# A change to a kernel

A Trainium2 kernel in raw Bass. Each change is traced through the code before it is run; then its result is given, and at the end why.

## The inputs

From the reference program:

~~~python
D_MODEL = 1024
BATCH = 1
SEQ = 512
DEPTH = 2
DEC_BATCH = 1
DEC_SEQ = 1024
PAST_LEN = 128
GRID_W = 64
BLOCK = 128
HEAD_DIM = 64
CONV_DIM = D_MODEL // 2
CONV_WIDTH = 31
WIN_HEADS = (D_MODEL // 2) // HEAD_DIM
WIN_KV_HEADS = 2
WINDOW = 128
ROT_DIM_B = HEAD_DIM // 4
ROPE_THETA_B = 500000.0
AX_HEADS = D_MODEL // HEAD_DIM
AX_KV_HEADS = 4
ROPE_THETA_C = 10000.0
N_EXPERTS = 16
D_EXPERT = D_MODEL
CAPACITY_FACTOR = 2
ALPHA = (2 * DEPTH) ** 0.25
BETA = (8 * DEPTH) ** -0.25
N_EVEN = (DEPTH + 1) // 2
N_ODD = DEPTH // 2
AB_Q = WIN_HEADS * HEAD_DIM
AB_KV = WIN_KV_HEADS * HEAD_DIM
AB_IN = 2 * CONV_DIM + AB_Q + 2 * AB_KV
C_Q = AX_HEADS * HEAD_DIM
C_KV = AX_KV_HEADS * HEAD_DIM
C_IN = C_Q + 2 * C_KV
LN_EPS = 1e-5
RMS_EPS = 1e-6
kernel_name = 'hybrid_conv_window_axial_ec_encoder'
_drawn_inputs = setup_inputs
def setup_inputs(seed: int = 0) -> dict:
    key = jax.random.key(seed)
    ks = jax.random.split(key, 24)
    nrm = jax.random.normal
    f32 = jnp.float32
    d = D_MODEL
    return {
        'x_prompt': nrm(ks[0], (BATCH, SEQ, d), f32),
        'x_sample': nrm(ks[1], (DEC_BATCH, DEC_SEQ, d), f32),
        'ab_w_in': nrm(ks[2], (N_EVEN, d, AB_IN), f32) * d ** -0.5,
        'ab_conv_w': nrm(ks[3], (N_EVEN, CONV_WIDTH, CONV_DIM), f32) * CONV_WIDTH ** -0.5,
        'ab_conv_b': nrm(ks[4], (N_EVEN, CONV_DIM), f32) * 0.02,
        'ab_conv_ln_g': 1.0 + 0.02 * nrm(ks[5], (N_EVEN, CONV_DIM), f32),
        'ab_conv_ln_b': 0.02 * nrm(ks[6], (N_EVEN, CONV_DIM), f32),
        'ab_sink': nrm(ks[7], (N_EVEN, WIN_HEADS), f32),
        'ab_w_out': nrm(ks[8], (N_EVEN, CONV_DIM + AB_Q, d), f32) * (CONV_DIM + AB_Q) ** -0.5 * BETA,
        'c_w_in': nrm(ks[9], (N_ODD, d, C_IN), f32) * d ** -0.5,
        'c_q_norm': 1.0 + 0.02 * nrm(ks[10], (N_ODD, HEAD_DIM), f32),
        'c_k_norm': 1.0 + 0.02 * nrm(ks[11], (N_ODD, HEAD_DIM), f32),
        'c_w_out': nrm(ks[12], (N_ODD, C_Q, d), f32) * C_Q ** -0.5 * BETA,
        'ln1_g': 1.0 + 0.02 * nrm(ks[13], (DEPTH, d), f32),
        'ln1_b': 0.02 * nrm(ks[14], (DEPTH, d), f32),
        'moe_router': nrm(ks[15], (DEPTH, d, N_EXPERTS), f32) * d ** -0.5,
        'moe_w_gate': nrm(ks[16], (DEPTH, N_EXPERTS, d, D_EXPERT), f32) * d ** -0.5,
        'moe_w_up': nrm(ks[17], (DEPTH, N_EXPERTS, d, D_EXPERT), f32) * d ** -0.5,
        'moe_w_down': nrm(ks[18], (DEPTH, N_EXPERTS, D_EXPERT, d), f32) * D_EXPERT ** -0.5 * BETA,
        'ln2_g': 1.0 + 0.02 * nrm(ks[19], (DEPTH, d), f32),
        'ln2_b': 0.02 * nrm(ks[20], (DEPTH, d), f32),
    }
def setup_inputs(seed=0):
    import zlib
    import numpy as np
    out = dict(_drawn_inputs(seed))
    spreads = {}
    factors = {'ab_conv_b': 8.0,
     'ab_conv_ln_g': 8.0,
     'ab_conv_ln_b': 8.0,
     'ab_sink': 45.566,
     'c_q_norm': 8.0,
     'c_k_norm': 8.0}
    for name, (base, spread) in spreads.items():
        noise = np.random.default_rng([zlib.crc32(name.encode()), seed]).standard_normal(out[name].shape)
        drawn = base * np.exp(spread * noise) if base else spread * noise
        out[name] = __import__('jax').numpy.asarray(drawn.astype(out[name].dtype))
    for name, factor in factors.items():
        out[name] = (out[name] * factor).astype(out[name].dtype)
    return out
~~~

## The kernel

This version passes the check below. Parts that the changes do not touch are left out, as marked.

~~~python
from contextlib import ExitStack, contextmanager
import numpy as np
import concourse.bass as bass
from concourse import mybir
P = 128
D = 1024
KD = D // P
SEQ = (512, 1024)
GROUP_TILES = tuple(s // P for s in SEQ)
GROUP_FIRST = (0, GROUP_TILES[0])
TILES = sum(GROUP_TILES)
TOK = TILES * P
HALF = 512
DEPTH = 2
DH = 64
CONV = 512
CT = CONV // P
TAPS = 31
WIN_H, WIN_KV = 8, 2
WIN_Q, WIN_KVD = WIN_H * DH, WIN_KV * DH
AB_IN = 2 * CONV + WIN_Q + 2 * WIN_KVD
ROT = DH // 4
# ... lines 23 to 26 left out
EXPERTS = 16
CAP = tuple(2 * s // EXPERTS for s in SEQ)
SLOTS = sum(CAP)
ALPHA = (2 * DEPTH) ** 0.25
SCALE = DH ** -0.5
LN_EPS = 1e-5
RMS_EPS = 1e-6
# ... lines 34 to 39 stand in the diff
ALU = mybir.AluOpType
ACT = mybir.ActivationFunctionType
AX = mybir.AxisListType
class Steps:
    def __init__(self, eng, sem):
        self.eng, self.sem, self.base, self.here = eng, sem, 0, 0
    def add(self, instruction):
        instruction.then_inc(self.sem, 1)
        self.here += 1
        return self.base + self.here
    def settle(self):
        self.eng.wait_ge(self.sem, self.base + self.here)
    def link(self, instruction):
        self.add(instruction)
        self.settle()
    @contextmanager
    def loop(self, turns, each):
        start = self.base + self.here
        with self.eng.Fori(0, turns) as i:
            self.base, self.here = start + i * each, 0
            yield i
            assert self.here == each, (self.here, each)
        self.base, self.here = start + turns * each, 0
class Tile:
    def __init__(self, i, n):
        self.t, self.pair, self.slot = i * 2 + n, i + n // 2, n % 2
        self.i, self.n = i, n
    def next(self, by=1):
        return Tile(self.i, self.n + by)
def tile_steps(loop, step):
    step(Tile(0, 0), True, True, False, False)
    step(Tile(0, 1), True, True, True, False)
    with loop as i:
        step(Tile(i, 2), True, True, True, True)
        step(Tile(i, 3), True, True, True, True)
    step(Tile(0, TILES - 2), True, True, True, True)
    step(Tile(0, TILES - 1), True, False, True, True)
    step(Tile(0, TILES), False, False, True, True)
    step(Tile(0, TILES + 1), False, False, False, True)
class Core:
    def __init__(self, nc):
        self.nc, self.count, self.stack, self.sems = nc, 0, None, None
# ... lines 82 to 91 left out
    def sb(self, name, shape, dt=F32):
        self.count += 1
        return self.stack.enter_context(self.nc.sbuf_tensor(f"{name}_{self.count}", shape, dt))
# ... lines 95 to 97 left out
    def sem(self, name):
        self.count += 1
        self.sems.append(self.nc.alloc_semaphore(f"{name}_{self.count}"))
        return self.sems[-1]
    def block(self):
        return self.nc.Block()
def next_address(nc):
    return -(-nc.sbuf_base // 32) * 32
def row_broadcast(vector, parts=P):
    return vector.rearrange("(o n) -> o n", o=1).to_broadcast([parts, vector.shape[0]])
def layer_norm_rows(nc, steps, row, out, stats, mv, gain, shift, var_ready, rstd_ready, tile):
# ... lines 109 to 115 left out
    steps.eng.wait_ge(rstd_ready, tile + 1)
# ... lines 117 to 127 left out
def tap(nc, conv, glu, taps, conv_b, ct, at, part):
    order = tap_order()
    step, one = order[at] - TAPS // 2, slice(ct, ct + 1)
    lo, hi = tap_reach(part, step)
    weight = taps[:, one, order[at]:order[at] + 1]
    if at == 0:
        return nc.vector.tensor_scalar(conv[:, one, lo:hi], glu[:, one, lo:hi], weight, conv_b[:, one], ALU.mult, ALU.add)
    return nc.vector.scalar_tensor_tensor(conv[:, one, lo:hi], glu[:, one, lo + step:hi + step], weight, conv[:, one, lo:hi], ALU.mult, ALU.add)
PROMPT_PART = (0, SEQ[0])
FIRST_PART = (SEQ[0], SEQ[0] + HALF - 16)
# ... lines 138 to 144 stand in the diff
    STEP_TAPS = 24
    CHUNK = AB_IN - UG
    with c.stage():
        wh, wl = c.sb("w_high", [P, KD, AB_IN], F32R), c.sb("w_low", [P, KD, AB_IN], F32R)
# ... lines 149 to 159 stand in the diff
        xl = nc.alloc_sbuf_tensor_at("x_low", [P, 2, D], F32R, offset=half_cat + 16 * D)
        raw_qkv = nc.alloc_sbuf_tensor_at("raw_qkv", [P, KD, CHUNK], F32, offset=under_cat)
        raw_ug = nc.alloc_sbuf_tensor_at("raw_ug", [P, 6, UG], F32, offset=under_cat)
        conv = cat[:, 0:CT, :]
        xT_ps, ug_ps, qkv_ps, q_ps, g_ps = c.ps("xT_ps", 1024), c.ps("ug_ps", 1024), c.ps("qkv_ps", 1024), c.ps("q_ps", WIN_Q), c.ps("g_ps", CONV)
        ident_in, taps_in, x_in = c.sem("ident_in"), c.sem("taps_in"), [c.sem("x_in0"), c.sem("x_in1")]
        qkv_in, ug_in = [c.sem(f"qkv_in{k}") for k in range(KD)], [c.sem(f"ug_in{k}") for k in range(KD)]
        qkv_high, qkv_low, ug_high, ug_low = (c.sem(n) for n in ("qkv_high", "qkv_low", "ug_high", "ug_low"))
        xT_done, xh_ready, xl_ready, qkv_done, copied, rotated, qkT_done, qT_ready, k_ready, q_stored = (
            c.sem(n) for n in ("xT_done", "xh_ready", "xl_ready", "qkv_done", "copied", "rotated", "qkT_done", "qT_ready", "k_ready", "q_stored"))
        ug_done, sig_ready, gl_ready, gT_done, glu_ready, dve, tapped, cleared = (
            c.sem(n) for n in ("ug_done", "sig_ready", "gl_ready", "gT_done", "glu_ready", "dve", "tapped", "cleared"))
        kv_cols, ug_cols = slice(UG, AB_IN), slice(0, UG)
        prompt = [(ct, at, PROMPT_PART) for at in range(TAPS) for ct in range(CT)]
        first = [(ct, at, FIRST_PART) for at in range(SOON_TAPS) for ct in range(CT)]
        todo = prompt + first
        with c.block() as block:
            @block.sync
            def _(sp):
                def load(t):
                    sp.dma_start(x[:, t % 2, :], m["x"][t * P:(t + 1) * P, :]).then_inc(x_in[t % 2], 16)
                    sp.dma_start(rope[:, t % 2, :], m["rope_b"][t * P:(t + 1) * P, :]).then_inc(x_in[t % 2], 16)
# ... lines 182 to 187 left out
                sp.dma_start(taps[:], m["conv_w"]).then_inc(taps_in, 16)
                sp.dma_start(conv_b[:], m["conv_b"]).then_inc(taps_in, 16)
# ... lines 190 to 204 left out
            def _(pe):
# ... lines 206 to 219 left out
                def product(t, out, at, parts, arrived):
                    for k in range(KD):
                        if t == 0:
                            pe.wait_ge(arrived, k + 1)
                        cols = slice(k * P, (k + 1) * P)
# ... lines 225 to 253 left out
            def _(act):
# ... lines 255 to 301 left out
            def _(v):
                s = Steps(v, dve)
                done = [0]
# ... lines 305 to 354 left out
def window_and_taps(c, m, keys, values, glu, cat, taps, conv_b, early):
# ... lines 356 to 361 left out
    with c.stage():
# ... lines 363 to 368 left out
        still = c.sb("still", [P, 1])
# ... lines 370 to 381 left out
        with c.block() as block:
            @block.sync
            def _(sp):
# ... lines 385 to 396 left out
            def _(pe):
                pe.wait_ge(loaded, 32)
                def qk(n):
# ... lines 400 to 404 left out
                    for j in range(2):
                        for kv in range(WIN_KV):
                            rows, h = slice(DH * kv, DH * (kv + 1)), 2 * kv + j
# ... lines 408 to 437 left out
            def _(v):
                s = Steps(v, dve)
                done = [0]
# ... lines 441 to 489 left out
            def _(act):
# ... lines 491 to 520 left out
def norm_channels(c, m, acc, cat):
    nc = c.nc
    with c.stage():
# ... lines 524 to 533 left out
        with c.block() as block:
            @block.sync
            def _(sp):
# ... lines 537 to 539 left out
            def _(pool):
# ... lines 541 to 543 left out
            def _(v):
# ... lines 545 to 559 left out
            def _(pe):
# ... lines 561 to 579 left out
            def _(act):
# ... lines 581 to 590 left out
                for n in range(chunks):
                    part = acc[:, :, n * HALF:(n + 1) * HALF]
                    act.wait_ge(normed, CT * (n + 1))
                    for ct in range(CT):
                        nc.scalar.activation(cat[:, ct, n * HALF:(n + 1) * HALF], part[:, ct, :], ACT.Silu,
                                             bias=par[:, 1, ct:ct + 1], scale=par[:, 0, ct:ct + 1]).then_inc(cat_done, 1)
def out_weight_rows(m, layer, k):
    w_out = m["ab_w_out"][0] if layer == 0 else m["c_w_out"][0]
    heads = [2 * k + side if layer == 0 and k < CT else k // 4 * 8 + side * 4 + k % 4 for side in range(2)]
# ... lines 600 to 606 stand in the diff
        raw = c.sb("w_raw", [P, 2, D]) if EARLY < KD else None
        wh = c.sb("w_high", [P, KD, D], F32R)
        wl = spare[:, 0:KD * D].rearrange("p (k n) -> p k n", k=KD)
        wr = c.sb("router", [P, KD, EXPERTS])
        ident = c.sb("ident", [P, P])
        gain, shift = c.sb("gain", [P, D]), c.sb("shift", [P, D])
        ah, al = (spare[:, (KD + 2 * n) * D:(KD + 2 * n + 2) * D].rearrange("p (u k n) -> p u k n", u=2, k=KD) for n in range(2))
        x = c.sb("x", [P, 2, D])
        row = c.sb("row", [P, D])
        stats, mv = c.sb("stats", [P, 12]), c.sb("mv", [P, 4])
        half = c.sb("minus_half", [P, 1])
        x1, ax1 = c.sb("x1", [P, 2, D]), c.sb("ax1", [P, 2, D])
        xT = c.sb("xT", [P, D])
        late = [] if EARLY == KD else [raw[:, 0, :], raw[:, 1, :], x1[:, 0, :], x1[:, 1, :], ax1[:, 0, :], ax1[:, 1, :], row[:], xT[:]]
        def raw_weight(k):
            return early[k] if k < EARLY else late[k - EARLY]
        def as_raw(k, view):
            return view if k >= EARLY else view.rearrange("p (j n) -> p j n", n=early[k].shape[2])
        prob, pr = c.sb("prob", [P, EXPERTS]), c.sb("prob_stats", [P, 4])
        y_ps, t_ps = [c.ps("y_ps0", D), c.ps("y_ps1", D)], c.ps("t_ps", D)
        r_ps, rT_ps = c.ps("r_ps", HALF), c.ps("rT_ps", HALF)
        tables_in, w_in, a_in = c.sem("tables_in"), [c.sem(f"w_in{k}") for k in range(KD)], [c.sem("a_in0"), c.sem("a_in1")]
        w_high, w_low, a_high, a_low = c.sem("w_high"), c.sem("w_low"), c.sem("a_high"), c.sem("a_low")
# ... lines 630 to 641 stand in the diff
                load(Tile(0, 0))
                sp.dma_start(ident[:], m["ident"]).then_inc(tables_in, 16)
                sp.dma_start(gain[:], row_broadcast(m["ln1_g"][layer])).then_inc(tables_in, 16)
# ... lines 645 to 655 stand in the diff
                pool.wait_ge(const, 1)
                with pool.Fori(0, TILES // 2) as i:
                    for u in range(2):
                        t = i * 2 + u
# ... lines 660 to 662 left out
            def _(pe):
                def products(at, h, arriving):
                    if h == 0:
                        pe.wait_ge(a_low, at.t + 1)
                        pe.wait_ge(res_done, at.t + 1)
                    cols = slice(h * HALF, (h + 1) * HALF)
# ... lines 669 to 676 left out
                def step(at, product, following, normed, routed):
                    before, old = at.next(-1), at.next(-2)
                    if product:
                        products(at, 0, not normed)
                    if routed:
                        pe.wait_ge(xT_ready, old.t + 1)
                        pe.wait_ge(prob_ready, old.t + 1)
                        for k in range(KD):
                            last = nc.tensor.matmul(r_ps[:, 0:EXPERTS], xT[:, k * P:(k + 1) * P], wr[:, k, :],
                                                    start=(k == 0), stop=(k == KD - 1))
                        last.then_inc(r_done, 1)
                    if product:
                        products(at, 1, False)
                    if normed:
                        pe.wait_ge(tables_in, 64)
                        pe.wait_ge(x1_ready, before.t + 1)
                        for k in range(KD):
                            last = nc.tensor.transpose(t_ps[:, k * P:(k + 1) * P], x1[:, before.slot, k * P:(k + 1) * P], ident[:])
                        last.then_inc(xT_done, 1)
                    if routed:
# ... lines 697 to 709 stand in the diff
                        v.wait_ge(y_done, new.t + 3)
                        v.wait_ge(a_in[new.slot], new.pair * 16 + 16)
                        nc.vector.scalar_tensor_tensor(row[:], x[:, new.slot, :], ALPHA, y_ps[new.slot][:], ALU.mult, ALU.add).then_inc(res_done, 1)
                        v.wait_ge(res_done, new.t + 3)
                        v.wait_ge(x1_out[new.slot], new.pair * 32 + 32)
                        v.wait_ge(xT_done, new.t + 1)
                        v.wait_ge(ax_ready, new.t + 1)
# ... lines 717 to 728 stand in the diff
                    v.wait_ge(w_high, k + 1)
                    if k and EARLY:
                        v.wait_ge(w_low, k)
# ... lines 732 to 744 stand in the diff
                        high(at.next())
                    if normed:
# ... lines 747 to 755 stand in the diff
                        nc.scalar.activation(prob[:], r_ps[:, 0:EXPERTS], ACT.Exp, bias=pr[:, 0:1], accum_out=pr[:, 1:2]).then_inc(exp_done, 1)
                    if normed:
                        act.wait_ge(xT_done, new.t + 3)
# ... lines 759 to 765 stand in the diff
                act.sem_inc(aff_ready, 1)
                act.sem_inc(rT_done, 1)
                for u in range(2):
                    act.sem_inc(x1_out[u], 32)
                for k in range(KD):
                    if k >= EARLY:
                        act.wait_ge(w_in[k], 32)
# ... lines 773 to 786 stand in the diff
    CHUNKS, PIECES = 6, 12
    RAW, SPLIT = 4, 4
    GU = KD
    QUADS = KD // 2
    TURN_AFTER = (3, 4, 5, 6)
    PAIRS = EXPERTS // 2
    with c.stage():
# ... lines 794 to 804 stand in the diff
        gsel = c.sb("gsel", [P, 2, 2])
        xs, xp = [c.sb(f"xs{u}", [P, D]) for u in range(2)], [c.sb(f"xp{u}", [P, D]) for u in range(2)]
        xT = c.sb("xT", [P, 2, KD, 2, SLOTS], F32R)
        gate_up, h = c.sb("gate_up", [P, 2, 2, SLOTS]), c.sb("h", [P, 2, SLOTS])
# ... lines 809 to 813 left out
        loaded, zeroed, chosen, listed, padded = (c.sem(n) for n in ("loaded", "zeroed", "chosen", "listed", "padded"))
        w_in = [c.sem(f"w_in{n}") for n in range(RAW)]
        x_in = [c.sem("x_in0"), c.sem("x_in1")]
        gids_ready, sids_ready, high_ready, low_ready, piece_done, turned, xh_ready, xT_ready = (
            c.sem(n) for n in ("gids_ready", "sids_ready", "high_ready", "low_ready", "piece_done", "turned", "xh_ready", "xT_ready"))
# ... lines 819 to 826 stand in the diff
            if n % PIECES < GU:
                at = n % 2 * P
                return slot.rearrange("p (n k f) -> p n k f", n=2, k=KD)[:, :, :, at:at + P]
            return slot.rearrange("p (n k f) -> p n k f", n=2, k=2)[:, n % 2, :, :]
        def split_view(part, n):
            slot = part[:, n % SPLIT, :]
            if n % PIECES < GU:
                return slot.rearrange("p (n k f) -> p n k f", n=2, k=KD)
            return slot.rearrange("p (k f) -> p k f", k=2)
# ... lines 836 to 843 left out
        with c.block() as block:
            @block.sync
            def _(sp):
# ... lines 847 to 864 left out
            def _(pool):
                def hold(at):
                    return pool.tensor_tensor(still[:, at:at + 1], still[:, 0:1], still[:, 0:1], ALU.add)
                def gather(u, picked, freed, at):
# ... lines 869 to 871 left out
                    hold(at)
                    pool.indirect_dma_start(out=xs[u][:], out_offset=None, in_=m["x1"],
                                            in_offset=bass.IndirectOffsetOnAxis(ap=gids[:, u, 0:1], axis=0)).then_inc(x_in[u], 16)
                    pool.indirect_dma_start(out=xp[u][0:PC, :], out_offset=None, in_=m["x1"],
                                            in_offset=bass.IndirectOffsetOnAxis(ap=gids[0:PC, u, 1:2], axis=0)).then_inc(x_in[u], 16)
                pool.sem_inc(turn_done, 2)
                pool.memset(still[:], 0.0).then_inc(zeroed, 1)
                pool.wait_ge(zeroed, 1)
                for u in range(2):
# ... lines 881 to 886 stand in the diff
                        e = i * 2 + u
                        pool.wait_ge(turn_done, e + 2)
                        if not at_last:
# ... lines 890 to 893 left out
                        hold(2)
                        pool.indirect_dma_start(out=m["acc"], out_offset=bass.IndirectOffsetOnAxis(ap=sids[:, u, 0:1], axis=0),
                                                in_=ys, in_offset=None, compute_op=ALU.add).then_inc(added, 16)
                        pool.indirect_dma_start(out=m["acc"], out_offset=bass.IndirectOffsetOnAxis(ap=sids[0:PC, u, 1:2], axis=0),
                                                in_=yp, in_offset=None, compute_op=ALU.add).then_inc(added, 16)
                        pool.wait_ge(added, e * 32 + 32)
                        hold(3).then_inc(turn_done, 1)
                pairs_of(pool, pair)
            @block.tensor
            def _(pe):
                def turn(u, first, q):
                    if q >= 2:
                        pe.wait_ge(xT_ready, first + q - 1)
# ... lines 907 to 914 left out
                pe.wait_ge(chosen, 1)
                nc.tensor.transpose(y_ps[:, 0:R], best[0:R, :], ident[0:R, 0:R])
                nc.tensor.transpose(y_ps[:, P:P + R], wheref[0:R, :], ident[0:R, 0:R]).then_inc(listed, 1)
# ... lines 918 to 921 left out
                def pair(i, at_last):
                    for u in range(2):
# ... lines 924 to 945 left out
                        for n in range(GU, PIECES):
                            pe.wait_ge(low_ready, e * PIECES + n + 1 + 2 * RAW)
                            wh, wl = split_view(high, n), split_view(low, n)
                            for j in range(2):
                                f = (n - GU) * 2 + j
                                pe.wait_ge(h_ready, e * KD + f + 1)
                                first, end = f == 0, f == KD - 1
                                for half in range(2):
                                    cols = slice(half * HALF, (half + 1) * HALF)
# ... lines 955 to 957 left out
                                def both(half):
                                    cols = slice(half * HALF, (half + 1) * HALF)
                                    return nc.tensor.matmul(yp_ps[:, cols], hT[:, f, SC:SC + 2 * PC], wh[:, j, cols], start=first, stop=end)
                                def rest(half):
                                    cols = slice(half * HALF, (half + 1) * HALF)
# ... lines 963 to 978 left out
            def _(act):
# ... lines 980 to 996 left out
                def pair(i, at_last):
                    for u in range(2):
# ... lines 999 to 1017 left out
                        nc.scalar.activation(yl[:], yp_ps[PC:2 * PC, :], ACT.Copy, scale=gsel[PC:2 * PC, u, 1:2]).then_inc(yl_ready, 1)
                        act.wait_ge(turn_done, e + 2)
                        nc.scalar.activation(ys, y_ps[:], ACT.Copy, scale=gsel[:, u, 0:1]).then_inc(ys_ready, 1)
                pairs_of(act, pair)
            @block.vector
            def _(v):
                s = Steps(v, dve)
                def pick_gather(u, e):
                    nc.vector.tensor_copy(gids[:, u, :], picks[:, :, bass.ds(e, 1)].rearrange("p g o -> p (g o)")).then_inc(gids_ready, 1)
                def pick_scatter(u, e):
                    v.wait_ge(turn_done, e + 1)
                    nc.vector.tensor_copy(gsel[:, u, :], gate_cols[:, :, bass.ds(e, 1)].rearrange("p g o -> p (g o)"))
                    nc.vector.tensor_copy(sids[:, u, :], picks[:, :, bass.ds(e, 1)].rearrange("p g o -> p (g o)")).then_inc(sids_ready, 1)
                def split(e, u, n):
                    v.wait_ge(high_ready, e * PIECES + n + 1)
                    at = u * PIECES + n
                    nc.vector.tensor_tensor(split_view(low, at), piece_view(at), split_view(high, at).bitcast(F32), ALU.subtract).then_inc(low_ready, 1)
                def turn(u, first, q):
                    v.wait_ge(xh_ready, first + q + 1)
                    nc.vector.tensor_tensor(xT[:, u, 2 * q:2 * q + 2, 1, :], turned_view(q),
                                            xT[:, u, 2 * q:2 * q + 2, 0, :].bitcast(F32), ALU.subtract).then_inc(xT_ready, 1)
                def rest_of_h(e, n):
# ... lines 1040 to 1042 left out
                    nc.vector.tensor_tensor(hT[:, n, SLOTS + PC:2 * SLOTS], hf[:, 0:SC], hT[:, n, 0:SC].bitcast(F32), ALU.subtract).then_inc(h_ready, 1)
# ... lines 1044 to 1046 left out
                s.add(nc.vector.memset(rows[:], 0))
                s.add(nc.vector.memset(gates[:], 0.0))
                s.add(nc.vector.memset(other, 0.0))
                s.add(nc.vector.memset(otherf, 0.0))
                s.link(nc.vector.memset(first[:], 0.0))
                for g, row in enumerate((PROMPT_ROW, 0)):
# ... lines 1053 to 1077 stand in the diff
                s.settle()
# ... lines 1079 to 1092 stand in the diff
                    turn(0, 0, q)
                def pair(i, at_last):
                    for u in range(2):
                        e = i * 2 + u
# ... lines 1097 to 1114 left out
                        v.wait_ge(turn_done, e + 2)
                        v.wait_ge(yl_ready, e + 1)
                        nc.vector.scalar_tensor_tensor(yp, yp_ps[0:PC, :], gsel[0:PC, u, 1:2], yl[:], ALU.mult, ALU.add).then_inc(yp_ready, 1)
                pairs_of(v, pair)
def project_axial(c, m, keys, values):
    nc = c.nc
    QK = AX_Q + AX_KVD
    HEADS = QK // DH
    BATCH = 12
    QW = 2 * AX_Q
    with c.stage():
# ... lines 1126 to 1131 left out
        x2 = c.sb("x2", [P, 2, D])
# ... lines 1133 to 1138 left out
        ra, rb = c.sb("ra", [P, HEADS, DH]), c.sb("rb", [P, HEADS, DH])
        qT = c.sb("qT", [P, 2, QW], F32R)
# ... lines 1141 to 1151 left out
        with c.block() as block:
            @block.sync
            def _(sp):
# ... lines 1155 to 1159 left out
                def load(a):
                    sp.dma_start(r[:, a.slot, :], m["acc"][bass.ds(a.t * P, P), :]).then_inc(r_in[a.slot], 16)
# ... lines 1162 to 1172 left out
            def _(pool):
# ... lines 1174 to 1189 left out
            def _(pe):
# ... lines 1191 to 1203 left out
                def step(a, products, following, rotary, old):
                    if old:
                        turn_qk(a.next(-2), 0)
                    for n in range(C_IN // HALF):
                        if products:
                            if n == 0:
                                pe.wait_ge(xT_ready, a.t + 1)
                                pe.wait_ge(copied, a.t + 1)
                            for k in range(KD):
                                if not rotary:
                                    pe.wait_ge(w_in[k], 16)
                                last = nc.tensor.matmul(qkv_ps[:, n * HALF:(n + 1) * HALF], xT[:, k * P:(k + 1) * P],
                                                        w[:, k, n * HALF:(n + 1) * HALF], start=(k == 0), stop=(k == KD - 1))
                            if n == C_IN // HALF - 1:
                                last.then_inc(qkv_done, 1)
                        if old and n == 0:
                            turn_qk(a.next(-2), 1)
                    if following:
                        turn_x(a.next())
# ... lines 1223 to 1226 left out
            def _(act):
# ... lines 1228 to 1240 left out
                def high(a):
                    act.wait_ge(rotated, a.t + 1)
                    act.wait_ge(qkT_done, a.t * 2 + 1)
                    heads = qk[:].rearrange("p (h d) -> p h d", d=DH)
# ... lines 1245 to 1259 left out
                def step(a, products, following, rotary, old):
                    if old:
                        copy_q(a.next(-2), 0)
                        copy_q(a.next(-2), 1)
                    if rotary:
                        high(a.next(-1))
                    if products:
                        copy_qkv(a)
                    if following:
                        copy_x(a.next())
                    if products:
                        square(a)
# ... lines 1272 to 1283 left out
            def _(v):
                s = Steps(v, dve)
                heads = qk[:].rearrange("p (h d) -> p h d", d=DH)
# ... lines 1287 to 1316 left out
                def step(a, products, following, rotary, old):
                    if following:
                        norm(a.next())
                    if rotary:
                        rotate(a.next(-1))
# ... lines 1322 to 1327 left out
def axial_attention(c, m, keys, values, cat, early):
# ... lines 1329 to 1333 left out
    with c.stage():
# ... lines 1335 to 1344 left out
        def schedule(eng, g, run):
            first, tiles = GROUP_FIRST[g], GROUP_TILES[g]
# ... lines 1347 to 1357 left out
        with c.block() as block:
            @block.sync
            def _(sp):
                sp.dma_start(ident[:], m["ident"]).then_inc(loaded, 16)
                def load(t):
                    for side in range(2):
                        sp.wait_ge(scores, number(t, side, SET))
                        sp.dma_start(q[:, side, :].bitcast(F32), m["qT_parts"][bass.ds(t * P, P), side * SET * P:(side + 1) * SET * P]).then_inc(q_in[side], 16)
# ... lines 1366 to 1377 left out
            def _(pe):
# ... lines 1379 to 1382 left out
                for g in range(len(SEQ)):
                    nk, first = SEQ[g], GROUP_FIRST[g]
# ... lines 1385 to 1425 left out
            def _(v):
                v.sem_inc(pT_ready, 1)
                for g in range(len(SEQ)):
                    nk, first = SEQ[g], GROUP_FIRST[g]
# ... lines 1430 to 1453 left out
            def _(act):
                act.sem_inc(expd, 2)
                act.sem_inc(o_out, 2)
                for g in range(len(SEQ)):
                    nk, first = SEQ[g], GROUP_FIRST[g]
# ... lines 1459 to 1479 left out
def final_norm(c, m):
    nc = c.nc
    with c.stage():
# ... lines 1483 to 1490 left out
        with c.block() as block:
            @block.sync
            def _(sp):
# ... lines 1494 to 1503 left out
            def _(act):
                for t in range(TILES):
# ... lines 1506 to 1509 left out
                    nc.scalar.activation(minus_mean[:, one], total[:, one], ACT.Copy, scale=-1.0 / D).then_inc(mean_ready, 1)
# ... lines 1511 to 1514 left out
            def _(pool):
# ... lines 1516 to 1522 left out
            def _(v):
# ... lines 1524 to 1533 left out
                for t in range(TILES):
                    variance(t)
                    one = slice(t, t + 1)
# ... lines 1537 to 1540 left out
def trunk(nc, m):
    m = dict(m)
    for name in ("x1", "x2", "acc", "qT"):
        m[name] = nc.dram_tensor(f"rows_{name}", (TOK, D), F32).ap()
# ... lines 1545 to 1552 stand in the diff
            with c.stage():
# ... lines 1554 to 1568 stand in the diff
            project_axial(c, m, keys, values)
# ... lines 1570 to 1577 stand in the diff
    a = {n: np.ascontiguousarray(inputs[n]) for n in
         ("ab_w_in", "ab_sink", "ab_w_out", "c_w_in", "c_q_norm", "c_k_norm", "c_w_out", "ln1_g", "ln1_b",
          "moe_router", "moe_w_gate", "moe_w_up", "moe_w_down", "ln2_g", "ln2_b")}
    a["x"] = np.concatenate([np.asarray(inputs["x_prompt"]).reshape(-1, D), np.asarray(inputs["x_sample"]).reshape(-1, D)])
    a["conv_w"] = np.ascontiguousarray(np.asarray(inputs["ab_conv_w"])[0].reshape(TAPS, CT, P).transpose(2, 1, 0))
    for n, name in (("conv_b", "ab_conv_b"), ("conv_g", "ab_conv_ln_g"), ("conv_beta", "ab_conv_ln_b")):
        a[n] = np.ascontiguousarray(np.asarray(inputs[name])[0].reshape(CT, P).T)
    a["ident"] = np.eye(P, dtype=f32)
    pos = np.concatenate([np.arange(n) for n in SEQ])
# ... lines 1587 to 1613 left out
~~~

## The check

Each version is built for the chip and then run in the instruction-level simulator with its race detector on. The run must end, and the outputs must be finite and agree with the reference within bounds. A version can fail by a data race, a semaphore race, a deadlock, NaN or inf, wrong values, a read of memory that it has not written, or a refusal by the build. The simulator fills memory that was never written with NaN and refuses most reads of bytes that still belong to an earlier tile. The race detector takes semaphore waits and drains, with what follows from them, as order. Queue order serves between TensorE's matmuls and transposes, except in the row-tile case below; on another engine it does not order a compute instruction's write after an earlier compute instruction's read, whatever the distance. It also counts as data races, when nothing orders them, two engines on one PSUM bank and 32-partition quadrant, reads included; two matmuls from different row tiles of one tiling mode into one bank and quadrant; and two Pool instructions in which different Q7 cores both read or both write the same 16 partitions, the cores being counted from each operand's start partition. A wait on an engine's compute instruction covers its earlier compute instructions. Most reads of SBUF or PSUM bytes last written under another tensor's name are refused, padding included.

## Change 1, to the kernel above

~~~diff
--- before.py
+++ after.py
@@ -34,6 +34,11 @@
 MASKED = -1.0e30
 PROMPT_ROW = 64
 SEGMENT_ROW = 32
+SEGMENT = tuple(n // 2 for n in SEQ)
+PICK_ROWS = PROMPT_ROW + SEGMENT_ROW + EXPERTS
+SAMPLE_ROWS = SEGMENT_ROW + EXPERTS
+ROUNDS = CAP[1] // 8
+SOON_ROUNDS = ROUNDS - CAP[0] // 8
 F32 = mybir.dt.float32
 F32R = mybir.dt.float32r
 U32 = mybir.dt.uint32
@@ -138,7 +143,7 @@
 SECOND_PART = (SEQ[0] + HALF - 16, TOK)
 SECOND_SPLIT = ((SEQ[0] + HALF - 16, SEQ[0] + HALF + 248), (SEQ[0] + HALF + 248, TOK))
 SOON_TAPS = 14
-def project_conv_window(c, m, glu, keys, values, cat, taps, conv_b, under_affinity, under_cat):
+def project_conv_window(c, m, glu, keys, values, cat, taps, conv_b, under_picks, under_cat):
     nc = c.nc
     QK = WIN_Q + WIN_KVD
     UG = 2 * CONV
@@ -149,11 +154,11 @@
         ident = c.sb("ident", [P, P])
         qk = c.sb("qk", [P, QK])
         rope = c.sb("rope", [P, 2, 2 * ROT])
-        sig = nc.alloc_sbuf_tensor_at("sig", [P, CONV], F32, offset=under_affinity)
-        qT = nc.alloc_sbuf_tensor_at("q_turned", [P, WIN_Q], F32, offset=under_affinity + 4 * CONV)
+        sig = nc.alloc_sbuf_tensor_at("sig", [P, CONV], F32, offset=under_picks)
+        qT = nc.alloc_sbuf_tensor_at("q_turned", [P, WIN_Q], F32, offset=under_picks + 4 * CONV)
         heads = QK // DH
-        ra = nc.alloc_sbuf_tensor_at("rope_a", [P, heads, ROT], F32, offset=under_affinity + 4 * (CONV + WIN_Q))
-        rb = nc.alloc_sbuf_tensor_at("rope_b", [P, heads, ROT], F32, offset=under_affinity + 4 * (CONV + WIN_Q + heads * ROT))
+        ra = c.sb("rope_a", [P, heads, ROT])
+        rb = nc.alloc_sbuf_tensor_at("rope_b", [P, heads, ROT], F32, offset=under_picks + 4 * (CONV + WIN_Q))
         half_cat = under_cat + 4 * CT * TOK
         x = nc.alloc_sbuf_tensor_at("x_rows", [P, 2, D], F32, offset=half_cat)
         xh = nc.alloc_sbuf_tensor_at("x_high", [P, 2, D], F32R, offset=half_cat + 8 * D)
@@ -600,7 +605,27 @@
     return [w_out[head * DH:(head + 1) * DH, :] for head in heads]
 def early_weight(keys, k):
     return keys[:, 2 * k:2 * k + 2, 0:SEQ[0]]
-def project_out(c, m, layer, early, x_src, cat, affinity, spare):
+class Picks:
+    def __init__(self, c):
+        self.left = c.sb("left", [PICK_ROWS, 2, SEGMENT[1]])
+        self.best, self.where = c.sb("best", [PICK_ROWS, CAP[1]]), c.sb("where", [PICK_ROWS, CAP[1]], U32)
+    def clear(self, nc):
+        return nc.vector.memset(self.left[:, 0, :], -1.0)
+    def place(self, tile):
+        g = 0 if tile < GROUP_FIRST[1] else 1
+        part, at = divmod((tile - GROUP_FIRST[g]) * P, SEGMENT[g])
+        row = (PROMPT_ROW if g == 0 else 0) + part * SEGMENT_ROW
+        return self.left[row:row + EXPERTS, 0, at:at + P]
+    def round(self, nc, steps, r):
+        rows = slice(0, SAMPLE_ROWS if r < SOON_ROUNDS else PICK_ROWS)
+        now, eight = self.left[rows, r % 2, :], slice(8 * r, 8 * r + 8)
+        steps.link(nc.vector.max(out=self.best[rows, eight], in_=now))
+        steps.add(nc.vector.max_index(out=self.where[rows, eight], in_max=self.best[rows, eight], in_values=now))
+        if r + 1 < ROUNDS:
+            steps.link(nc.vector.match_replace(out=self.left[rows, (r + 1) % 2, :], in_to_replace=self.best[rows, eight], in_values=now, imm_value=-2.0))
+        else:
+            steps.settle()
+def project_out(c, m, layer, early, x_src, cat, picks, spare):
     nc = c.nc
     with c.stage():
         EARLY = len(early)
@@ -630,12 +655,20 @@
         y_done, res_done, var_ready, rstd_ready, x1_ready, ax_ready, xT_done, xT_ready, r_done, neg_ready, exp_done, prob_ready, rT_done, aff_ready, dve, const = (
             c.sem(n) for n in ("y_done", "res_done", "var_ready", "rstd_ready", "x1_ready", "ax_ready", "xT_done", "xT_ready", "r_done",
                                "neg_ready", "exp_done", "prob_ready", "rT_done", "aff_ready", "dve", "const"))
+        blank = c.sem("blank")
+        def row_of(t):
+            return (t + GROUP_FIRST[1]) % TILES
+        def tile_rows(t):
+            return slice(row_of(t) * P, (row_of(t) + 1) * P)
+        def steps_of(step):
+            for t in range(TILES + 2):
+                step(Tile(0, t), t < TILES, t + 1 < TILES, 1 <= t <= TILES, t >= 2)
         x1_out = [c.sem("x1_out0"), c.sem("x1_out1")]
         with c.block() as block:
             @block.sync
             def _(sp):
                 def load(a):
-                    sp.dma_start(x[:, a.slot, :], x_src[bass.ds(a.t * P, P), :]).then_inc(a_in[a.slot], 16)
+                    sp.dma_start(x[:, a.slot, :], x_src[tile_rows(a.t), :]).then_inc(a_in[a.slot], 16)
                 for k in range(EARLY, KD):
                     for side, rows in enumerate(out_weight_rows(m, layer, k)):
                         sp.dma_start(raw_weight(k)[DH * side:DH * (side + 1), :], rows).then_inc(w_in[k], 16)
@@ -645,11 +678,9 @@
                 sp.dma_start(shift[:], row_broadcast(m["ln1_b"][layer])).then_inc(tables_in, 16)
                 sp.dma_start(wr[:], m["moe_router"][layer].rearrange("(k p) n -> p k n", p=P)).then_inc(tables_in, 16)
                 load(Tile(0, 1))
-                with sp.Fori(0, TILES // 2 - 1) as i:
-                    for n in range(2):
-                        at = Tile(i, 2 + n)
-                        sp.wait_ge(res_done, at.t + 1)
-                        load(at)
+                for t in range(2, TILES):
+                    sp.wait_ge(res_done, t + 1)
+                    load(Tile(0, t))
             @block.gpsimd
             def _(pool):
                 pool.memset(half[:], -0.5).then_inc(const, 1)
@@ -697,13 +728,19 @@
                         pe.wait_ge(prob_ready, old.t + 2)
                         pe.wait_ge(aff_ready, old.t + 1)
                         nc.tensor.transpose(rT_ps[0:EXPERTS, 0:P], prob[:], ident[:]).then_inc(rT_done, 1)
-                tile_steps(pe.Fori(0, TILES // 2 - 2), step)
+                steps_of(step)
             @block.vector
             def _(v):
                 s = Steps(v, dve)
+                done = [0]
+                def rounds(count):
+                    v.wait_ge(aff_ready, GROUP_TILES[1] + 1)
+                    for _ in range(count):
+                        picks.round(nc, s, done[0])
+                        done[0] += 1
                 def low(a):
                     v.wait_ge(a_high, a.t + 1)
-                    nc.vector.tensor_tensor(al[:, a.slot, :, :], cat[:, :, bass.ds(a.t * P, P)], ah[:, a.slot, :, :].bitcast(F32), ALU.subtract).then_inc(a_low, 1)
+                    nc.vector.tensor_tensor(al[:, a.slot, :, :], cat[:, :, tile_rows(a.t)], ah[:, a.slot, :, :].bitcast(F32), ALU.subtract).then_inc(a_low, 1)
                 def step(at, product, following, normed, routed):
                     new, old = at.next(-1), at.next(-2)
                     if normed:
@@ -717,12 +754,16 @@
                         layer_norm_rows(nc, s, row[:], x1[:, new.slot, :], stats, mv, gain[:], shift[:], var_ready, rstd_ready, new.t).then_inc(x1_ready, 1)
                     if following:
                         low(at.next())
+                    if at.t == TILES + 1:
+                        rounds(SOON_ROUNDS - done[0])
                     if routed:
                         v.wait_ge(r_done, old.t + 1)
                         nc.vector.tensor_reduce(pr[:, 0:1], r_ps[:, 0:EXPERTS], AX.X, ALU.max, negate=True).then_inc(neg_ready, 1)
                         v.wait_ge(exp_done, old.t + 1)
                         s.link(nc.vector.reciprocal(pr[:, 2:3], pr[:, 1:2]))
                         nc.vector.tensor_scalar(prob[:], prob[:], pr[:, 2:3], None, ALU.mult).then_inc(prob_ready, 1)
+                    if at.t >= GROUP_TILES[1] + 2:
+                        rounds(SOON_ROUNDS // 4 if at.t <= TILES else 0)
                 v.sem_inc(res_done, 2)
                 v.sem_inc(prob_ready, 1)
                 for k in range(KD):
@@ -732,13 +773,15 @@
                     nc.vector.tensor_tensor(as_raw(k, wl[:, k, :]), raw_weight(k), as_raw(k, wh[:, k, :]).bitcast(F32), ALU.subtract).then_inc(w_low, 1)
                     if k == 0:
                         low(Tile(0, 0))
+                picks.clear(nc).then_inc(blank, 1)
                 v.wait_ge(tables_in, 64)
-                tile_steps(s.loop(TILES // 2 - 2, 2 * (5 + 1)), step)
+                steps_of(step)
+                assert done[0] == SOON_ROUNDS
             @block.scalar
             def _(act):
                 def high(a):
                     act.wait_ge(y_done, a.t + 1)
-                    nc.scalar.activation(ah[:, a.slot, :, :], cat[:, :, bass.ds(a.t * P, P)], ACT.Copy).then_inc(a_high, 1)
+                    nc.scalar.activation(ah[:, a.slot, :, :], cat[:, :, tile_rows(a.t)], ACT.Copy).then_inc(a_high, 1)
                 def step(at, product, following, normed, routed):
                     new, old = at.next(-1), at.next(-2)
                     if following:
@@ -747,9 +790,9 @@
                         act.wait_ge(x1_ready, new.t + 1)
                         act.wait_ge(x1_out[new.slot], new.pair * 32 + 32)
                         nc.scalar.activation(ax1[:, new.slot, :], x1[:, new.slot, :], ACT.Copy, scale=ALPHA).then_inc(ax_ready, 1)
-                        act.dma_start(m["x1"][bass.ds(new.t * P, P), :], x1[:, new.slot, :]).then_inc(x1_out[new.slot], 16)
+                        act.dma_start(m["x1"][tile_rows(new.t), :], x1[:, new.slot, :]).then_inc(x1_out[new.slot], 16)
                         act.wait_ge(ax_ready, new.t + 3)
-                        act.dma_start(m["acc"][bass.ds(new.t * P, P), :], ax1[:, new.slot, :]).then_inc(x1_out[new.slot], 16)
+                        act.dma_start(m["acc"][tile_rows(new.t), :], ax1[:, new.slot, :]).then_inc(x1_out[new.slot], 16)
                     if routed:
                         act.wait_ge(neg_ready, old.t + 1)
                         act.wait_ge(rT_done, old.t + 1)
@@ -759,7 +802,9 @@
                         nc.scalar.activation(xT[:], t_ps[:], ACT.Copy).then_inc(xT_ready, 1)
                     if routed:
                         act.wait_ge(rT_done, old.t + 2)
-                        nc.scalar.activation(affinity[:, bass.ds(old.t * P, P)], rT_ps[0:EXPERTS, 0:P], ACT.Copy).then_inc(aff_ready, 1)
+                        if old.t == 0:
+                            act.wait_ge(blank, 1)
+                        nc.scalar.activation(picks.place(row_of(old.t)), rT_ps[0:EXPERTS, 0:P], ACT.Copy).then_inc(aff_ready, 1)
                 act.sem_inc(xT_done, 2)
                 act.sem_inc(y_done, 2)
                 act.sem_inc(ax_ready, 2)
@@ -773,14 +818,12 @@
                     nc.scalar.activation(as_raw(k, wh[:, k, :]), raw_weight(k), ACT.Copy).then_inc(w_high, 1)
                     if k == 0:
                         high(Tile(0, 0))
-                tile_steps(act.Fori(0, TILES // 2 - 2), step)
+                steps_of(step)
                 for u in range(2):
                     act.wait_ge(x1_out[u], 32 * (TILES // 2) + 32)
-def experts(c, m, layer, affinity):
+def experts(c, m, layer, selected):
     nc = c.nc
     R = PROMPT_ROW + EXPERTS
-    ROWS = R + SEGMENT_ROW
-    SEGMENT = tuple(n // 2 for n in SEQ)
     N = SEGMENT[1]
     BEST = CAP[1]
     SC, PC = CAP[1], CAP[0]
@@ -794,11 +837,11 @@
         ident = c.sb("ident", [P, P])
         gates, rows = c.sb("gates", [P, 2 * PROMPT_ROW]), c.sb("rows", [P, 2 * PROMPT_ROW], U32)
         work = c.sb("work", [P, 2, D])
-        left, ys, yp = work[0:ROWS, :, 0:N], work[:, 0, :], work[0:PC, 1, :]
+        ys, yp = work[:, 0, :], work[0:PC, 1, :]
         yl = c.sb("yl", [PC, D])
-        best, where, wheref = c.sb("best", [ROWS, BEST]), c.sb("where", [ROWS, BEST], U32), c.sb("wheref", [ROWS, BEST])
+        best, where, wheref = selected.best, selected.where, c.sb("wheref", [PICK_ROWS, BEST])
         other, otherf, kept = work[0:R, 0, N:N + BEST], work[0:R, 1, N:N + BEST], work[0:R, 0, N + BEST:N + 2 * BEST]
-        first = c.sb("first", [ROWS, 1])
+        first = c.sb("first", [PICK_ROWS, 1])
         raw = c.sb("raw", [P, RAW, 4 * D])
         high, low = c.sb("high", [P, SPLIT, 2 * D], F32R), c.sb("low", [P, SPLIT, 2 * D], F32R)
         gids, sids = c.sb("gids", [P, 2, 2], U32), c.sb("sids", [P, 2, 2], U32)
@@ -819,8 +862,8 @@
         cross_ready = c.sem("cross_ready")
         summed, silu_ready, h_made, hi_ready, h_ready, yl_ready, ys_ready, yp_ready, added, dve = (
             c.sem(n) for n in ("summed", "silu_ready", "h_made", "hi_ready", "h_ready", "yl_ready", "ys_ready", "yp_ready", "added", "dve"))
-        turn_done = c.sem("turn_done")
-        still = c.sb("still", [P, 6])
+        turn_done, fetched = c.sem("turn_done"), c.sem("fetched")
+        still = c.sb("still", [P, 7])
         picks, gate_cols = rows[:].rearrange("p (g e) -> p g e", g=2), gates[:].rearrange("p (g e) -> p g e", g=2)
         def piece_view(n):
             slot = raw[:, n // 2 % RAW, :]
@@ -881,6 +924,7 @@
                     pool.memset(xp[u][PC:P, :], 0.0).then_inc(padded, 1)
                     pool.wait_ge(padded, u + 1)
                 gather(0, 1, None, 4)
+                hold(6).then_inc(fetched, 1)
                 gather(1, 2, None, 5)
                 def pair(i, at_last):
                     for u in range(2):
@@ -1053,25 +1097,13 @@
                     for part in range(2):
                         at = GROUP_FIRST[g] * P + part * SEGMENT[g]
                         s.add(nc.vector.memset(first[row + part * SEGMENT_ROW:row + part * SEGMENT_ROW + EXPERTS, :], float(at)))
-                s.link(nc.vector.memset(left, -1.0))
-                for g, row in enumerate((PROMPT_ROW, 0)):
-                    for part in range(2):
-                        at = GROUP_FIRST[g] * P + part * SEGMENT[g]
-                        row += part * SEGMENT_ROW
-                        s.add(nc.vector.tensor_copy(left[row:row + EXPERTS, 0, 0:SEGMENT[g]], affinity[:, at:at + SEGMENT[g]]))
-                s.settle()
-                for r in range(BEST // 8):
-                    now, eight = left[:, r % 2, :], slice(8 * r, 8 * r + 8)
-                    s.link(nc.vector.max(out=best[:, eight], in_=now))
-                    s.add(nc.vector.max_index(out=where[:, eight], in_max=best[:, eight], in_values=now))
-                    if r + 1 < BEST // 8:
-                        s.link(nc.vector.match_replace(out=left[:, (r + 1) % 2, :], in_to_replace=best[:, eight], in_values=now, imm_value=-2.0))
-                s.settle()
+                for r in range(SOON_ROUNDS, ROUNDS):
+                    selected.round(nc, s, r)
                 s.link(nc.vector.tensor_scalar(wheref[:], where[:], first[:], None, ALU.add))
                 for row, count in ((0, SC), (PROMPT_ROW, PC)):
-                    of = slice(row + SEGMENT_ROW, row + SEGMENT_ROW + EXPERTS)
-                    s.add(nc.vector.tensor_copy(other[row:row + EXPERTS, 0:count], best[of, 0:count][:, ::-1]))
-                    s.add(nc.vector.tensor_copy(otherf[row:row + EXPERTS, 0:count], wheref[of, 0:count][:, ::-1]))
+                    of, cols = slice(row + SEGMENT_ROW, row + SEGMENT_ROW + EXPERTS), slice(BEST - count, BEST)
+                    s.add(nc.vector.tensor_copy(other[row:row + EXPERTS, cols], best[of, cols][:, ::-1]))
+                    s.add(nc.vector.tensor_copy(otherf[row:row + EXPERTS, cols], wheref[of, cols][:, ::-1]))
                 s.settle()
                 s.add(nc.vector.tensor_tensor(kept, best[0:R, :], other, ALU.is_ge))
                 s.add(nc.vector.tensor_tensor(wheref[0:R, :], wheref[0:R, :], otherf, ALU.subtract))
@@ -1079,14 +1111,15 @@
                 s.add(nc.vector.tensor_tensor(best[0:R, :], best[0:R, :], other, ALU.max))
                 s.add(nc.vector.tensor_tensor(wheref[0:R, :], wheref[0:R, :], kept, ALU.mult))
                 s.settle()
-                s.add(nc.vector.tensor_copy(best[PROMPT_ROW:R, PC:2 * PC], best[PROMPT_ROW:R, 0:PC]))
-                s.settle()
-                nc.vector.tensor_tensor(wheref[0:R, :], wheref[0:R, :], otherf, ALU.add).then_inc(chosen, 1)
+                s.add(nc.vector.tensor_copy(best[PROMPT_ROW:R, 0:PC], best[PROMPT_ROW:R, PC:2 * PC]))
+                s.link(nc.vector.tensor_tensor(wheref[0:R, :], wheref[0:R, :], otherf, ALU.add))
+                nc.vector.tensor_copy(wheref[PROMPT_ROW:R, 0:PC], wheref[PROMPT_ROW:R, PC:2 * PC]).then_inc(chosen, 1)
                 v.wait_ge(listed, 1)
                 nc.vector.tensor_copy(gates[:, 0:R], y_ps[:, 0:R])
                 s.link(nc.vector.tensor_copy(rows[:, 0:R], y_ps[:, P:P + R]))
                 pick_gather(0, 0)
                 pick_gather(1, 1)
+                v.wait_ge(fetched, 1)
                 for n in range(SPLIT - 1):
                     split(0, 0, n)
                 for q in range(QUADS):
@@ -1545,8 +1578,8 @@
     m["qT_parts"] = nc.dram_tensor("rows_qT_parts", (TOK, 2 * AX_Q), F32).ap()
     c = Core(nc)
     with c.stage():
-        under_affinity = next_address(nc)
-        affinity = c.sb("affinity", [EXPERTS, TOK])
+        under_picks = next_address(nc)
+        picks = Picks(c)
         with c.stage():
             under_cat = next_address(nc)
             cat = c.sb("cat", [P, KD, TOK])
@@ -1554,15 +1587,15 @@
                 keys, values = c.sb("keys", [P, TOK + 2 * P]), c.sb("values", [P, TILES + 2, WIN_KVD])
                 glu = c.sb("glu", [P, CT, TOK])
                 taps, conv_b = c.sb("taps", [P, CT, TAPS]), c.sb("conv_b", [P, CT])
-                project_conv_window(c, m, glu, keys, values, cat, taps, conv_b, under_affinity, under_cat)
+                project_conv_window(c, m, glu, keys, values, cat, taps, conv_b, under_picks, under_cat)
                 under_weights = nc.sbuf_usable_end // 32 * 32 - 4 * KD * D
                 weights = nc.alloc_sbuf_tensor_at("early_weights", [P, KD, 2, HALF], F32, offset=under_weights)
                 early = [weights[:, k, :, :] for k in range(KD)]
                 window_and_taps(c, m, keys, values, glu, cat, taps, conv_b, early)
                 norm_channels(c, m, cat[:, 0:CT, :], cat)
             spare = c.sb("spare", [P, (KD + 4) * D], F32R)
-            project_out(c, m, 0, early, m["x"], cat, affinity, spare[:])
-        experts(c, m, 0, affinity)
+            project_out(c, m, 0, early, m["x"], cat, picks, spare[:])
+        experts(c, m, 0, picks)
         with c.stage():
             under_keys = nc.alloc_sbuf_tensor_at("under_keys", [P, 2 * AX_KV, TOK], F32, offset=next_address(nc))
             keys, values = c.sb("keys", [P, 2 * AX_KV, TOK], F32R), c.sb("values", [P, TILES, AX_KVD])
@@ -1570,8 +1603,8 @@
             cat = c.sb("cat", [P, KD, TOK])
             early = [early_weight(under_keys, k) for k in range(3)]
             axial_attention(c, m, keys, values, cat, early)
-            project_out(c, m, 1, early, m["x2"], cat, affinity, keys[:].rearrange("p k n -> p (k n)"))
-        experts(c, m, 1, affinity)
+            project_out(c, m, 1, early, m["x2"], cat, picks, keys[:].rearrange("p k n -> p (k n)"))
+        experts(c, m, 1, picks)
         final_norm(c, m)
 def host_arrays(inputs):
     f32 = np.float32
~~~

### Trace

1. The hunks, in order.
- Constants: `SEGMENT` = (256, 512), `PICK_ROWS` = 112, `SAMPLE_ROWS` = 48, `ROUNDS` = 128 // 8 = 16, `SOON_ROUNDS` = 16 - 64 // 8 = 8.
- `project_conv_window`: `sig`, `q_turned` and `rope_b` move under the picks; `rope_a` gets its own space.
- New class `Picks`: `left` [112, 2, 512], `best` and `where` [112, 128], with `clear`, `place`, `round`.
- `project_out`: new semaphore `blank`; `row_of`, `tile_rows`, `steps_of`; loops unrolled; sample tiles go first; eight rounds are interleaved on the Vector queue; ScalarE writes `left` directly.
- `experts`: `best` and `where` come from `selected`; rounds 8 to 15 run there; prompt results lie in columns 64:128; new `fetched`, and `still` has 7 columns.
- `trunk`: `picks` replaces `affinity`.

2. Space and overlap. `left` takes 2 * 512 * 4 = 4096 bytes, `best` 512, `where` 512, in all 5120 against 6144 for `affinity`. Under it, `sig` takes 0 to 2048, `q_turned` 2048 to 4096 and `rope_b` 4096 to 4096 + 10 * 16 * 4 = 4736. All fit below 5120. `rope_a` adds 640 bytes where 1024 were freed. There is no growth at this peak. It does follow that `best` (4096 to 4608) and the first 128 bytes of `where` (4608 to 4736) carry `rope_b` bytes on 128 partitions.

3. Tile order. `row_of(0)` = 4, `row_of(7)` = 11, `row_of(8)` = 0, `row_of(11)` = 3. Loads, `cat` slices in `high` and `low`, and stores of `x1` and `acc` all use `tile_rows`. `Tile(0, t)` gives t, slot t % 2 and pair t // 2, as the semaphore counts want. The flags of `steps_of`: t=0 has product and following; t=1 adds normed; t=2 adds routed; t=11 drops following; t=12 has normed and routed; t=13 routed only. These equal the old eight kinds of call.

4. `place`. Tile 4 gives g=1, (0, 0), row 0; tile 8 gives 4*128 = 512, so part 1, row 32; tile 11 gives row 32, column 384. Tile 0 gives row 64, tile 2 gives part 1, row 96. Starts are 0, 32, 64 and 96, quadrant starts. ScalarE reads PSUM fp32 and writes SBUF, which it may do.

5. Can the rounds start before the sample scores arrive? `aff_ready` starts at 1 through `act.sem_inc(aff_ready, 1)`. `v.wait_ge(aff_ready, GROUP_TILES[1] + 1)` waits for 9, which is old.t = 7, written in step 9. The first rounds come at the end of step 10, so ScalarE's write in step 9 does not depend on them. Rounds: steps 10, 11, 12 give 2 each, step 13 gives 8 - 6 = 2 before its routed part, then 0. `assert done[0] == SOON_ROUNDS` holds, and no cycle forms.

6. Do `clear` and the ScalarE writes race? ScalarE's `act.wait_ge(blank, 1)` at old.t == 0 orders them, and the `aff_ready` wait carries that back to the Vector reads. Later prompt writes land on partitions 64:80 and 96:112, while early rounds touch 0:48 only. These are disjoint.

7. Inside `round`. `max` is linked; `max_index` is added, then `match_replace` is linked, which waits for both. Round r writes slot (r+1) % 2, last read in round r-1, already settled. Round 7 reads slot 1 and writes slot 0 for rows 0:48. Round 8, in `experts`, reads `left[0:112, 0, :]`: rows 0:48 from round 7, rows 48:112 from `clear` and `place`. All of it is written under the name `left`. Round 15 takes the `settle` branch.

8. What do `best` and `where` hold afterwards? Rounds 0 to 7 write `best[0:48, 0:64]` and `where[0:48, 0:64]`. Rounds 8 to 15 write rows 0:112, columns 64:128. Nothing printed writes rows 48:112, columns 0:64 of either: `clear` covers only `left[:, 0, :]`, and `Picks.__init__` only allocates.

9. Who reads that corner? The first reader is `nc.vector.tensor_scalar(wheref[:], where[:], first[:], None, ALU.add)`, over all 112 rows and all 128 columns. It includes `where[48:112, 0:64]`. By step 2, in layer 0, columns 0:32 of it still hold bytes written under `rope_b`, and columns 32:64 lie past `rope_b`, at bytes 4736 to 4864, where nothing printed has written. The check refuses both kinds.

10. Does a later fix-up precede it? `tensor_copy(best[PROMPT_ROW:R, 0:PC], best[PROMPT_ROW:R, PC:2 * PC])` fills `best[64:80, 0:64]`, but only after `kept` was made from `best[0:R, :]`, `best` took its max over `best[0:R, :]`, and `wheref` was added. The matching `wheref` copy is last of all. Rows 48:64, columns 0:64 get no copy and are also fed to the PE transpose of `best[0:R, :]`. The copies repair the prompt values, not the earlier reads. Could the left-out lines 1044 to 1046 clear the corner? In the old code all rounds wrote all rows, and the printed memsets that follow name only `rows`, `gates`, `other`, `otherf`, `first`. Nothing seen suggests it.

11. The reversed copies. `cols` is 0:128 for the sample and 64:128 for the prompt; `of` is 32:48 or 96:112. These read written cells. Columns 0:64 of `other` at rows 64:80 stay 0.0 from the memset. This part is sound.

12. `fetched`. Pool increments it by `hold(6)` after `gather(0, ...)`, whose indices come from `pick_gather(0, 0)`, issued before `v.wait_ge(fetched, 1)`. Column 6 exists in `still`. The wait is met once per block.

13. Ranking. Layout, schedule, semaphores and space hold up. The read of `where[48:112, 0:64]` in layer 0's `experts` is certain on every schedule and comes before any output. The forecast is a refused read of unwritten bytes or of bytes left by `rope_b`.

Verdict before the run: it reads memory that it has not written, or goes out of bounds (chance of passing: 5 in 100).

### Result

The version read memory that it had not written, or went out of bounds.

~~~text
RuntimeError: Attempt to read data for sbuf tensor where_3 (id: 8) accessed memory that's potentially conflicting with
  - rope_b_51 (line 161, 
~~~

## Trying a fix

Steps 8 to 10 found this. The message, cut after "(line 161, ", names `where_3` and `rope_b_51`, line 161: the corner `where[48:112, 0:64]` over old `rope_b` bytes. The same corner of `best` is unwritten; both need a write before the rounds begin, which `clear` precedes in each layer.

~~~diff
--- before.py
+++ after.py
@@ -611,4 +611,6 @@
         self.best, self.where = c.sb("best", [PICK_ROWS, CAP[1]]), c.sb("where", [PICK_ROWS, CAP[1]], U32)
     def clear(self, nc):
+        nc.vector.memset(self.best[:], 0.0)
+        nc.vector.memset(self.where[:], 0)
         return nc.vector.memset(self.left[:, 0, :], -1.0)
     def place(self, tile):
~~~

All 112 rows of `best` and `where` become written under their own names. The increment of `blank` sits on the last memset and covers the two before it; ScalarE's wait and `aff_ready` carry that to round 0. The zeros stay finite through the selection, and prompt columns 0:64 are replaced later. No space or counts change. The remaining risk is a second fault further on in `experts`, hidden by the early stop. Chance of passing: 84 in 100.

The patched version passed the check.

The pass confirms the cause and that no hidden fault followed; it was not run on a chip. The patch cures the read and gives up nothing of the change. "over old `rope_b` bytes" holds for columns 0:32 only. "need a write before the rounds begin" is too strict: the check asks for a write of that corner ahead of its first read. Whether the `best` memset was needed was not tested alone.

## Why change 1 failed

The check decides: most reads of bytes never written, or last written under another tensor's name, are refused, and this `tensor_scalar` read is one of them. Before the change every round wrote all rows of `best[:, eight]` and `where[:, eight]`, so the full-tile reads met only written cells.

On a chip the code points to no harm: the stale integers become finite floats, prompt columns 0:64 are overwritten, and no expert selects the rest. Stale `best` holds rope products, presumably finite, though the lines writing them are left out.

The trace in hindsight. The forecast was right. Steps 8 and 9 decided it and hold, with step 2's byte map giving the name in the message. The bytes recount, 4096 + 640 = 4736 and (4736 - 4608) / 4 = 32 columns, and so do the rounds, 2 + 2 + 2 + 2 = 8. Step 8's "Nothing printed writes rows 48:112, columns 0:64 of either" holds for `where`; for `best` it holds only up to the max over `best[0:R, :]` and the copy into `best[PROMPT_ROW:R, 0:PC]`, which step 10 names and which come after the first read of that corner. In step 10 "`wheref` was added" fits the `tensor_scalar` add; the add of `otherf` to `wheref` comes after the `best` copy. Step 10 rested in part on a guess about left-out lines 1044 to 1046; the result settles it, as nothing there cleared the corner of `where`. The patched version keeps the schedule, `blank`, `fetched` and the layout, and so supports steps 3 to 7, 11 and 12 in the simulator only.

To carry over. When a loop that filled a whole tile is narrowed to some rows for its early rounds, mark the row and column rectangle that no round writes any more, and check every later read that touches any part of it, with the tensors that formerly lay under those bytes.
